# A change to a kernel

A Trainium2 kernel in raw Bass. Each change is traced through the code before it is run; then its result is given, and at the end why.

## The inputs

From the reference program:

~~~python
D_MODEL = 1024
BATCH = 1
SEQ = 256
DEPTH = 2
M_HEADS = 4
M_HEAD_DIM = 64
M_WIDTH = M_HEADS * M_HEAD_DIM
A_HEADS = 8
A_HEAD_DIM = 64
A_WIDTH = A_HEADS * A_HEAD_DIM
S_GROUPS = 16
S_GROUP_DIM = 16
S_WIDTH = S_GROUPS * S_GROUP_DIM
S_STATE = 64
D_MIX = M_WIDTH + A_WIDTH + S_WIDTH
CONV_K = 4
M_CHUNK = 64
MOBA_BLOCK = 256
MOBA_TOPK = 3
MOBA_QCHUNK = 32
ROPE_THETA = 500000.0
ROPE_DIM = A_HEAD_DIM // 4
N_GROUPS = 4
EXPERTS_PER_GROUP = 8
N_EXPERTS = N_GROUPS * EXPERTS_PER_GROUP
EXPERT_TOPK = 2
D_EXPERT = 512
DISPATCH_BLOCK = 128
EPS = 1e-6
COL_SIZES = [M_WIDTH, M_WIDTH, M_WIDTH, M_WIDTH, M_HEADS, M_HEADS,
             A_WIDTH, A_WIDTH, A_WIDTH,
             S_WIDTH]
D_IN = int(sum(COL_SIZES))
COL_SPLITS = [int(c) for c in np.cumsum(COL_SIZES)[:-1]]
kernel_name = "hymba_style_mlstm_moba_s5_hmoe"
F32 = jnp.float32
~~~

The reference program's inputs, by name, type and shape:

~~~text
x: float32 [1, 256, 1024]
norm1_g: float32 [2, 1024]
w_in: float32 [2, 1024, 2824]
m_bias_i: float32 [2, 4]
m_bias_f: float32 [2, 4]
m_conv_w: float32 [2, 4, 512]
m_conv_b: float32 [2, 512]
m_out_g: float32 [2, 4, 64]
a_q_g: float32 [2, 64]
a_k_g: float32 [2, 64]
a_out_g: float32 [2, 8, 64]
s_a_re: float32 [2, 16, 64]
s_a_im: float32 [2, 16, 64]
s_b_re: float32 [2, 16, 64, 16]
s_b_im: float32 [2, 16, 64, 16]
s_c_re: float32 [2, 16, 16, 64]
s_c_im: float32 [2, 16, 16, 64]
s_d: float32 [2, 16, 16]
s_log_dt: float32 [2, 16]
s_glu_w: float32 [2, 256, 256]
s_glu_b: float32 [2, 256]
s_out_g: float32 [2, 16, 16]
w_out: float32 [2, 1024, 1024]
norm2_g: float32 [2, 1024]
r_group_w: float32 [2, 1024, 4]
r_group_b: float32 [2, 4]
r_expert_w: float32 [2, 1024, 32]
r_expert_b: float32 [2, 32]
e_w_gate: float32 [2, 32, 1024, 512]
e_w_up: float32 [2, 32, 1024, 512]
e_w_down: float32 [2, 32, 512, 1024]
~~~

## The kernel

This version passes the check below. Parts that the changes do not touch are left out, as marked.

~~~python
from contextlib import ExitStack
import numpy as np
import concourse.bass as bass
from concourse import mybir
L = 2
T = 256
D = 1024
P = 128
NT = T // P
KD = D // P
DIN = 2824
MH, AH, HD = 4, 8, 64
SG, SH, SS = 16, 16, 64
ST = SG * SS // P
# ... lines 15 to 23 left out
TURN = 6.283185
ROUND = 12582912.0
# ... lines 26 to 32 left out
C_IDENT = 0
# ... lines 34 to 38 left out
C_T = 768
# ... lines 40 to 46 left out
NC = C_MHALF + 2
R_CW, R_CB, R_MG, R_AG, R_SG, R_SD, R_GB, R_LR, R_LI, R_DT = 0, 16, 20, 22, 26, 28, 30, 32, 40, 48
NR = 56
# ... lines 50 to 71 left out
def build(nc, out, consts, x, norm1_g, w_in, m_bias_i, m_bias_f, m_conv_w, m_conv_b, m_out_g, a_q_g, a_k_g, a_out_g,
          s_a_re, s_a_im, s_b_re, s_b_im, s_c_re, s_c_im, s_d, s_log_dt, s_glu_w, s_glu_b, s_out_g, w_out, norm2_g,
          r_group_w, r_group_b, r_expert_w, r_expert_b, e_w_gate, e_w_up, e_w_down):
    with ExitStack() as ctx:
        def sb(name, shape, dt=F32):
            return ctx.enter_context(nc.sbuf_tensor(name, shape, dt))
        def sem(name):
            return ctx.enter_context(nc.semaphore(name))
        ring = sb("ring", [P, 3, 8192])
        flat = ring[:, :, :].rearrange("p q n -> p (q n)")
        cst = sb("cst", [P, NC])
# ... lines 83 to 85 left out
        mixT = sb("mixT", [P, KD, T])
        rows = sb("rows", [R_DT, P])
        ldt = sb("ldt", [ST, 2 + P])
        pc = sb("pc", [P, NR])
# ... lines 90 to 95 left out
        qk = sb("qk", [P, NT, 2, 512])
        qkT = sb("qkT", [P, 2, 4, T])
        av = sb("av", [P, NT, 512])
        scr = sb("scr", [P, 1024])
        conv = sb("conv", [P, 4, T + 3])
        qkm = sb("qkm", [P, 4, T])
        vm = sb("vm", [P, NT, T])
        so = sb("so", [P, NT, T])
        tab = sb("tab", [P, 2, ST, T])
        uT = sb("uT", [P, 2, T])
        bT = sb("bT", [P, 4, P])
        cT = sb("cT", [P, 4, P])
# ... lines 108 to 110 left out
        before = sb("before", [1, 2])
        idx = sb("idx", [P, 2, NT, 8], U32)
        gain = av[:, :, :].rearrange("p a n -> p (a n)")
        bmat = bc[:, 0, :, :].rearrange("p r (i h) -> p r i h", h=SH)
# ... lines 115 to 117 left out
        rnd = mixT[:, 0:4, :]
        bu = xs[:, 0, :].rearrange("p (b c t) -> p b c t", b=2, c=2)
        zz = xs[:, 1, :].rearrange("p (b c t) -> p b c t", b=2, c=2)
# ... lines 121 to 134 left out
        PS = ctx.enter_context(nc.psum_tensor("PS", [P, 8, 512], F32))
        ident = cst[:, C_IDENT:C_IDENT + P]
        ones = cst[:, C_ONES:C_ONES + P]
        eps = cst[:, C_EPS:C_EPS + 1]
# ... lines 139 to 162 left out
        s_bb = sem("B_discrete")
        s_bTp = sem("B_turned")
        s_bT = sem("BT_ready")
        s_dt = sem("steps_exponent")
# ... lines 167 to 173 stand in the diff
        s_cvz = sem("conv_zeros")
        s_cy = sem("conv_done")
        s_ce = sem("conv_exp")
# ... lines 177 to 179 left out
        s_aq = sem("aqk_copied")
        s_av = sem("av_ready")
# ... lines 182 to 196 left out
        s_mixm = sem("m_mixed")
# ... lines 198 to 201 left out
        s_qT = sem("qkT_ready")
# ... lines 203 to 213 left out
        s_bup = sem("bu_product")
        s_bu = sem("bu_copied")
        s_wi = sem("w_im")
        s_zi = sem("z_scanned")
        s_xr = sem("state_re")
        s_xi = sem("state_im")
        s_y = sem("y_product")
# ... lines 221 to 260 left out
        def wait_product(eng, product, n):
            s, per, c = product
            eng.wait_ge(s, n * per + c)
# ... lines 264 to 266 left out
        mag, phih, phil, dtc, fr, fi, den, t0, t1 = (sc(8 + 8 * i) for i in range(9))
        emt = small[:, 80:88].rearrange("p (j h) -> p j h", j=NT)
        aT = small[:, 88:104].rearrange("p (j w h) -> p j w h", j=NT, w=2)
        mden = small[:, 104:112].rearrange("p (j h) -> p j h", j=NT)
# ... lines 271 to 314 left out
            return ap[bass.ds(l, 1)]
        block = ctx.enter_context(nc.Block())
        def wait_apart(eng, s, value):
# ... lines 318 to 323 stand in the diff
            h0 = (0, 4, 1, 5)[u - 2]
            return 1, T, range(h0, h0 + 3, 2)
        def load_small(eng, l):
            eng.dma_start(gain, at(norm1_g, l)[0:1, :].broadcast_to([P, D])).then_inc(s_gain[0], 16)
            n = 0
            def par(dst, src):
                nonlocal n
                n += 1
                eng.dma_start(dst, src).then_inc(s_par, 16)
            def row(r, src, k):
                par(rows[r:r + k, :], src)
            row(R_LR, at(s_a_re, l).rearrange("l (i a) s -> (l i) (a s)", a=2), ST)
            row(R_LI, at(s_a_im, l).rearrange("l (i a) s -> (l i) (a s)", a=2), ST)
# ... lines 337 to 339 left out
            row(R_MG, at(m_out_g, l).rearrange("l (c h) d -> (l c) (h d)", h=2), 2)
# ... lines 341 to 344 left out
            for r, (b, c) in enumerate(((s_b_re, s_c_re), (s_b_im, s_c_im))):
                par(bmat[:, r], at(b, l).rearrange("l (i a) s h -> (l a s) i h", a=2))
# ... lines 347 to 350 left out
            par(qkg[:, 0, :], at(a_q_g, l).broadcast_to([P, HD]))
            par(qkg[:, 1, :], at(a_k_g, l).broadcast_to([P, HD]))
            par(rw[:, :, 0:4], at(r_group_w, l).rearrange("l (p k) n -> (l p) k n", k=KD))
            par(rw[:, :, 4:36], at(r_expert_w, l).rearrange("l (p k) n -> (l p) k n", k=KD))
            par(rb[:, 0:4], at(r_group_b, l).broadcast_to([P, 4]))
# ... lines 356 to 358 left out
        def _(sp):
# ... lines 360 to 406 left out
            with sp.Fori(0, L - 1) as l:
                layer(l, False)
            layer(L - 1, True)
# ... lines 410 to 415 stand in the diff
            def rsqrt_rows(n):
                pool.wait_ge(s_ss, n + 1)
                pool.tensor_tensor(rs, ss, cst[:, C_MHALF:C_MHALF + 2], ALU.pow).then_inc(s_rs, 1)
# ... lines 419 to 448 stand in the diff
                    if i >= 2:
                        pool.wait_ge(s_xr, ST * l + (i - 1))
                    pool.tensor_tensor(ptmp[:, 0, :], tab[:, 0, i, :], bu[:, b, 1, :], ALU.mult)
                    pool.tensor_tensor(ptmp[:, 1, :], tab[:, 1, i, :], bu[:, b, 0, :], ALU.mult)
                    pool.drain()
                    pool.tensor_tensor(zz[:, b, 1, :], ptmp[:, 0, :], ptmp[:, 1, :], ALU.subtract).then_inc(s_wi, 1)
                    pool.drain()
                def turn_out(i):
                    b = i % 2
                    pool.wait_ge(s_zi, ST * l + (i + 1))
                    pool.tensor_tensor(ptmp[:, 0, :], tab[:, 1, i, :], zz[:, b, 0, :], ALU.mult)
                    pool.tensor_tensor(ptmp[:, 1, :], tab[:, 0, i, :], zz[:, b, 1, :], ALU.mult)
                    pool.drain()
                    pool.tensor_tensor(bu[:, b, 1, :], ptmp[:, 0, :], ptmp[:, 1, :], ALU.add).then_inc(s_xi, 1)
                    pool.drain()
                pool.wait_ge(s_tab, 2 * l + 1)
                turn_in(0)
                for i in range(ST):
                    if i + 1 == ST // 2:
                        pool.wait_ge(s_tab, 2 * l + 2)
                    if i + 1 < ST:
                        turn_in(i + 1)
                    turn_out(i)
                wait_apart(pool, s_pv, 6 * l + 6)
                pool.dma_start(gain, at(norm2_g, l)[0:1, :].broadcast_to([P, D])).then_inc(s_gain[1], 16)
                rsqrt_rows(2 * l + 1)
        @block.scalar
        def _(act):
            def slots(S, n):
                act.wait_ge(S.gath, n + 1)
                act.copy(xTe, PS[:, 0:2, :].rearrange("p b n -> p (b n)")).then_inc(S.xte, 1)
                wait_product(act, S.gate, n)
                act.activation(es, PS[:, 2, :], ACT.Exp, scale=-1.0).then_inc(S.eg, 1)
                act.wait_ge(S.hps, n + 1)
                act.copy(hTe, PS[:, 4, :]).then_inc(S.hte, 1)
                wait_product(act, S.down, n)
                act.copy(Y, PS[:, 6:8, :].rearrange("p b n -> p (b n)")).then_inc(S.ys, 1)
            def half_turned(n, j):
                for b in (1, 3):
                    act.wait_ge(s_xT, 8 * n + 4 * j + b + 1)
                    act.copy(hT[:, 2 * b:2 * b + 2, :].rearrange("p k t -> p (k t)"), PS[:, b, :]).then_inc(s_hTa, 1)
            act.dma_start(cst[:, :], consts).then_inc(s_cst, 16)
            act.dma_start(xres[:, :, :], x_v).then_inc(s_x, 16)
            act.wait_ge(s_cst, 16)
            with act.Fori(0, L) as l:
                half_turned(l, 0)
                act.wait_ge(s_pc, l + 1)
                act.activation(dtc, pc[:, R_DT:R_DT + ST], ACT.Exp).then_inc(s_dt, 1)
                act.wait_ge(s_lr, l + 1)
                act.activation(mag, t0, ACT.Exp).then_inc(s_mag, 1)
                act.wait_ge(s_pj, 12 * l + 1)
                act.copy(uT[:, :, :].rearrange("p a n -> p (a n)"), PS[:, 0, :]).then_inc(s_uT, 1)
                act.wait_ge(s_cvz, l + 1)
                for c in range(2):
                    act.wait_ge(s_pj, 12 * l + (3 + c))
                    act.copy(conv[:, 2 * c:2 * c + 2, 3:T + 3],
                             PS[:, 2 + c, :].rearrange("p (a t) -> p a t", a=2)).then_inc(s_cv, 1)
                act.wait_ge(s_cTp, l + 1)
                act.copy(cT[:, :, :].rearrange("p a n -> p (a n)"), PS[:, 5, :]).then_inc(s_cT, 1)
# ... lines 508 to 511 left out
                for j in range(NT):
                    act.wait_ge(s_pj, 12 * l + (5 + j))
                    act.copy(vm[:, j, :], PS[:, j, 0:256]).then_inc(s_vm, 1)
                    act.activation(so[:, j, :], PS[:, j, 256:512], ACT.Exp, scale=-1.0).then_inc(s_oe, 1)
                act.wait_ge(s_cy, l + 1)
                act.activation(scr[:, :], qkm[:, :, :].rearrange("p c t -> p (c t)"), ACT.Exp,
                               scale=-1.0).then_inc(s_ce, 1)
                for a in range(2):
# ... lines 520 to 525 stand in the diff
                    return act.activation(out_, out_, ACT.Exp, scale=-0.5)
                def copy_bu(i):
                    act.wait_ge(s_bup, ST * l + (i + 1))
                    if i >= 2:
                        act.wait_ge(s_y, ST * l + (i - 1))
# ... lines 531 to 536 stand in the diff
                        act.wait_ge(s_pm, MH * l + (h - 1))
                    act.activation(dec[:, h % 2, 0:256], PS[:, 4, 0:256], ACT.Exp, bias=aT[:, 0, 0, h:h + 1])
                    act.activation(dec[:, h % 2, 256:384], PS[:, 4, 256:384], ACT.Exp,
                                   bias=aT[:, 1, 0, h:h + 1]).then_inc(s_de, 1)
# ... lines 541 to 561 stand in the diff
                    if u >= 2:
                        act.wait_ge(s_pTp, 6 * l + (u - 1))
                    for i, h in enumerate(hs):
                        last = act.activation(prob[:, u % 2, w * i:w * i + w], PS[:, u % 2, w * i:w * i + w], ACT.Exp,
# ... lines 566 to 572 stand in the diff
                act.wait_ge(s_ge, l + 1)
                act.activation(scr[:, 512:1024], scr[:, 512:1024], ACT.Exp, scale=-1.5957691216057308).then_inc(s_gx, 1)
                act.wait_ge(s_glu, l + 1)
                for c in range(2):
                    last = act.activation(scr[:, 512 + T * c:512 + T * c + T], PS[:, 6, T * c:T * c + T], ACT.Exp,
                                          bias=ngb[:, c:c + 1], scale=-1.0)
                last.then_inc(s_glx, 1)
                act.wait_ge(s_ym, l + 1)
                act.activation(scr[:, 512:1024], PS[:, 7, :], ACT.Ln, bias=eps)
                act.drain()
                act.activation(scr[:, 512:1024], scr[:, 512:1024], ACT.Exp, scale=-0.5).then_inc(s_yr, 1)
# ... lines 584 to 596 left out
        def _(dve):
# ... lines 598 to 645 left out
            def bcast(ap, n):
                return ap.unsqueeze(len(ap.shape)).broadcast_to(list(ap.shape) + [n])
            dve.wait_ge(s_cst, 16)
            dve.wait_ge(s_x, 16)
            with dve.Fori(0, L) as l:
                dve.wait_ge(s_par, l * (16 * NPAR) + 16 * NPAR)
                V.tensor_copy(ldt[:, 2:2 + P].rearrange("i (a s) -> i a s", a=2),
                              ldt[:, 0:2].unsqueeze(2).broadcast_to([ST, 2, SS])).then_inc(s_dr, 1)
                norm_rows(2 * l, l, 0)
                dve.wait_ge(s_pcp, l + 1)
                V.tensor_copy(pc[:, :], PS[:, 4, 0:NR]).then_inc(s_pc, 1)
                V.drain()
                cm = scr[:, 0:512].rearrange("p (r c a s) -> p r c a s", r=2, c=2, a=2)
                msk = cst[:, C_CMASK:C_CMASK + P].rearrange("p (a s) -> p a s", a=2)
                for r, sign in enumerate((1.0, -1.0)):
                    for c in range(2):
                        last = V.scalar_tensor_tensor(cm[:, r, c], msk, sign,
                                                      cmat[:, r, c, :].unsqueeze(1).broadcast_to([P, 2, SS]),
                                                      ALU.mult, ALU.mult)
                last.then_inc(s_cm, 1)
                V.tensor_scalar(ngb, pc[:, R_GB:R_GB + 2], -1.0, None, ALU.mult)
                lr, li = pc[:, R_LR:R_LR + ST], pc[:, R_LI:R_LI + ST]
                dve.wait_ge(s_dt, l + 1)
                V.tensor_tensor(t0, lr, dtc, ALU.mult).then_inc(s_lr, 1)
                V.tensor_tensor(t1, li, dtc, ALU.mult)
                V.drain()
                V.tensor_scalar(t1, t1, 0.15915494309189535, None, ALU.mult)
                V.drain()
                V.tensor_scalar(phih, t1, ROUND, -ROUND, ALU.add, ALU.add)
                V.drain()
                V.tensor_tensor(t1, t1, phih, ALU.subtract)
                V.drain()
                V.tensor_scalar(phih, t1, GRID, -GRID, ALU.add, ALU.add)
                V.drain()
                V.tensor_tensor(phil, t1, phih, ALU.subtract).then_inc(s_phi, 1)
                dve.wait_ge(s_pj, 12 * l + 2)
                gf, gn, gl, gB, ga, gM = (gr[:, i, :] for i in range(6))
                V.tensor_scalar(gf, PS[0:MH, 1, 256:512], bi[:, 1:2], None, ALU.add)
# ... lines 684 to 689 stand in the diff
                    V.tensor_scalar(qkm[:, c, :], conv[:, c, 0:T], pc[:, R_CW + c:R_CW + c + 1],
                                    pc[:, R_CB + c:R_CB + c + 1], ALU.mult, ALU.add)
                for k in range(1, 4):
# ... lines 693 to 695 left out
                    for c in range(4):
                        last = V.scalar_tensor_tensor(qkm[:, c, :], conv[:, c, k:k + T],
                                                      pc[:, R_CW + 4 * k + c:R_CW + 4 * k + c + 1], qkm[:, c, :],
# ... lines 699 to 701 left out
                V.scalar_tensor_tensor(gf, gf, 0.0, gl, ALU.min, ALU.subtract)
                V.drain()
                V.tensor_tensor_scan(gB, cst[0:MH, C_ONES:C_ONES + 1].broadcast_to([MH, T]), gf, 0.0, ALU.mult, ALU.add)
                V.drain()
                V.tensor_tensor(ga, ga, gB, ALU.subtract)
# ... lines 707 to 709 left out
                V.scalar_tensor_tensor(gB, gB, -1.0, gM, ALU.mult, ALU.subtract)
                V.tensor_scalar(gM, gM, -1.0, None, ALU.mult).then_inc(s_gm, 1)
                dve.wait_ge(s_ce, l + 1)
                qf = qkm[:, :, :].rearrange("p c t -> p (c t)")
                V.tensor_scalar(scr[:, :], scr[:, :], 1.0, None, ALU.add)
                V.drain()
                V.reciprocal(scr[:, :], scr[:, :])
                V.drain()
                V.tensor_tensor(qf, qf, scr[:, :], ALU.mult).then_inc(s_qkm, 1)
                dve.wait_ge(s_oe, 2 * l + 2)
                sf = so[:, :, :].rearrange("p j n -> p (j n)")
                V.tensor_scalar(sf, sf, 1.0, None, ALU.add)
                V.drain()
# ... lines 723 to 728 stand in the diff
                        V.tensor_tensor(scr[:, 0:512], qk[:, j, a, :], qk[:, j, a, :], ALU.mult)
                        V.drain()
                        last = V.tensor_reduce(qss[:, j, a, :], scr[:, 0:512].rearrange("p (h d) -> p h d", h=AH), X,
# ... lines 732 to 737 stand in the diff
                        dve.wait_ge(s_qr, l + 1)
                    v = qk[:, j, a, :].rearrange("p (h d) -> p h d", h=AH)
                    V.tensor_tensor(v, v, bcast(qss[:, j, a, :], HD), ALU.mult)
                    V.drain()
                    V.tensor_tensor(v, v, qkg[:, a, :].unsqueeze(1).broadcast_to([P, AH, HD]), ALU.mult)
                    V.drain()
                    cs = cst[:, C_COS + 8 * j:C_COS + 8 * j + 8].unsqueeze(1).broadcast_to([P, AH, 8])
                    sn = cst[:, C_SIN + 8 * j:C_SIN + 8 * j + 8].unsqueeze(1).broadcast_to([P, AH, 8])
                    w = scr[:, 0:256].rearrange("p (n h d) -> p n h d", n=4, h=AH)
                    V.tensor_tensor(w[:, 0], v[:, :, 0:8], cs, ALU.mult)
                    V.tensor_tensor(w[:, 1], v[:, :, 8:16], sn, ALU.mult)
                    V.tensor_tensor(w[:, 2], v[:, :, 8:16], cs, ALU.mult)
                    V.tensor_tensor(w[:, 3], v[:, :, 0:8], sn, ALU.mult)
                    V.drain()
# ... lines 752 to 806 stand in the diff
                V.tensor_copy(mden, PS[:, 5, 384:392].rearrange("p (j h) -> p j h", j=NT))
                V.drain()
                V.scalar_tensor_tensor(mden, mden, -1.0, mden, ALU.mult, ALU.max)
                V.drain()
                V.tensor_tensor(mden, mden, emt, ALU.max)
                V.drain()
# ... lines 813 to 829 stand in the diff
                hf_ = qkm[:, 0:2, :].rearrange("p c n -> p (c n)")
                V.tensor_tensor(hf_, hf_, sf, ALU.mult).then_inc(s_hm, 1)
# ... lines 832 to 864 stand in the diff
                    dve.wait_ge(s_as, 6 * l + (u + 1))
                    V.tensor_reduce(m, PS[:, u % 2, :].rearrange("p (h k) -> p h k", k=w), X, ALU.max)
# ... lines 867 to 873 left out
                def heads(j):
                    dve.wait_ge(s_pv, 6 * l + (2 if j == 0 else 6))
                    dve.wait_ge(s_pr, 6 * l + (2 if j == 0 else 6))
                    V.reciprocal(ars[:, j, :], ars[:, j, :])
                    V.drain()
                    o = qk[:, j, 0, :].rearrange("p (h d) -> p h d", h=AH)
                    V.tensor_tensor(o, PS[:, 4 + j, :].rearrange("p (h d) -> p h d", h=AH), bcast(ars[:, j, :], HD), ALU.mult)
                    V.drain()
                    V.tensor_tensor(scr[:, 512:1024], qk[:, j, 0, :], qk[:, j, 0, :], ALU.mult)
                    V.drain()
                    V.tensor_reduce(oss[:, j, :], scr[:, 512:1024].rearrange("p (h d) -> p h d", h=AH), X,
# ... lines 885 to 920 stand in the diff
                    for i in range(2):
                        last = V.tensor_scalar(mixT[:, 2 + 2 * c + i, :], PS[:, 2 + c, T * i:T * i + T],
                                               pc[:, R_AG + 2 * c + i:R_AG + 2 * c + i + 1], None, ALU.mult)
                    last.then_inc(s_mixa, 1)
                dve.wait_ge(s_y, ST * l + ST)
                dve.wait_ge(s_xi, ST * l + ST)
                y_, e_ = scr[:, 0:512], scr[:, 512:1024]
                for c in range(2):
                    V.scalar_tensor_tensor(y_[:, T * c:T * c + T], uT[:, c, :], pc[:, R_SD + c:R_SD + c + 1],
# ... lines 930 to 939 left out
                V.reciprocal(e_, e_)
# ... lines 941 to 945 left out
                V.reciprocal(e_, e_)
# ... lines 947 to 973 left out
                V.tensor_tensor(pex, lg[:, :, 0:4], gmx[:, :, 0:1].broadcast_to([P, NT, 4]), ALU.subtract).then_inc(s_rg, 1)
# ... lines 975 to 987 left out
                V.tensor_tensor(dif, emx[:, :, 1:2], emx[:, :, 0:1], ALU.subtract).then_inc(s_rv, 1)
# ... lines 989 to 1057 left out
        def _(pe):
# ... lines 1059 to 1133 left out
            with pe.Fori(0, L) as l:
# ... lines 1135 to 1137 left out
                pe.transpose(PS[:, 4, R_DT:NR], ldt[:, 2:2 + P], ident[0:ST, 0:ST]).then_inc(s_pcp, 1)
# ... lines 1139 to 1182 left out
                def decay(h):
                    if h == 0:
                        pe.wait_ge(s_gT, l + 1)
                    else:
                        pe.wait_ge(s_de, MH * l + h)
                    for o, t0_, n in ((0, 0, T), (T, P, P)):
                        pe.matmul(PS[:, 4, o:o + n], cst[0:MH, C_SEL + P * h:C_SEL + P * h + P],
                                  gr[:, 5, t0_:t0_ + n], start=True, stop=False)
                        last = pe.matmul(PS[:, 4, o:o + P], mqk, ident, start=False, stop=True)
                    last.then_inc(s_dp, 1)
                def score(h):
                    r = slice(64 * (h % 2), 64 * (h % 2) + 64)
                    for o, s0, t0_, n in ((0, 0, 0, T), (T, P, P, P)):
                        last = pe.matmul(PS[:, 5, o:o + n], qkm[r, 2 + h // 2, s0:s0 + P], qkm[r, h // 2, t0_:t0_ + n],
                                         start=True, stop=True)
                    last.then_inc(s_sp, 1)
                def turn_b():
                    pe.wait_ge(s_bb, l + 1)
                    for i in range(4):
                        last = pe.transpose(PS[:, 6, P * i:P * i + P], scr[:, 512 + P * i:512 + P * i + P], ident)
                    last.then_inc(s_bTp, 1)
                def bu_product(i):
                    r = slice(32 * (i % 4), 32 * (i % 4) + 32)
                    if i == 0:
                        pe.wait_ge(s_bT, l + 1)
                    else:
                        pe.wait_ge(s_bu, ST * l + i)
                    for c in range(2):
                        last = pe.matmul(PS[:, 6, T * c:T * c + T], bT[r, 2 * c + i // 4, :], uT[r, i // 4, :],
                                         start=True, stop=True)
                    last.then_inc(s_bup, 1)
                def v_part(h):
# ... lines 1215 to 1217 left out
                    if h % 2 == 0:
                        pe.wait_ge(s_aq, 4 * l + (j + 1))
                    for k in range(4 * (h % 2), 4 * (h % 2) + 4):
                        last = pe.matmul(PS[:, 2 + j, :], hT[:, k, P * j:P * j + P], wchunk(5)[:, k, 0:512],
# ... lines 1222 to 1242 stand in the diff
                        pe.matmul(dst(1), pm[:, P:T], rhs(0), start=True, stop=False)
                        last = pe.matmul(dst(1), pm[:, T:T + P], rhs(1), start=False, stop=True)
# ... lines 1245 to 1257 stand in the diff
                                  qkT[r, 1, h // 2, 0:w], start=True, stop=False)
                        last = pe.matmul(PS[:, u % 2, w * i + w - P:w * i + w], ident, mqk, start=False, stop=True)
                    last.then_inc(s_as, 1)
# ... lines 1261 to 1288 stand in the diff
                        pe.wait_ge(s_pT, 6 * l + (u - 1))
                    for i in range(4):
                        last = pe.transpose(PS[:, 2 + u % 2, P * i:P * i + P], prob[:, u % 2, P * i:P * i + P], ident)
                    last.then_inc(s_pTp, 1)
                def values(u):
                    j, w, hs = unit(u)
                    pe.wait_ge(s_pT, 6 * l + (u + 1))
                    for i, h in enumerate(hs):
                        for k in range(w // P):
# ... lines 1298 to 1333 stand in the diff
                        for j in range(NT):
                            o = T * i + P * j
                            last = pe.transpose(PS[:, 2 + c, o:o + P], qk[:, j, 0, P * (2 * c + i):P * (2 * c + i) + P],
                                                ident)
                    last.then_inc(s_onT, 1)
                def out_part(j, ks):
                    for n2 in range(2):
                        for k in ks:
                            last = pe.matmul(PS[:, 2 * j + n2, :], mixT[:, k, P * j:P * j + P],
# ... lines 1343 to 1348 left out
                for co in range(2):
                    for ci in range(2):
                        last = pe.matmul(PS[:, 6, T * co:T * co + T], gluw[:, ci, P * co:P * co + P],
                                         scr[:, T * ci:T * ci + T], start=ci == 0, stop=ci == 1)
# ... lines 1353 to 1355 left out
                for c in range(2):
                    last = pe.matmul(PS[:, 7, T * c:T * c + T], cst[:, C_BLK:C_BLK + P], scr[:, 512 + T * c:512 + T * c + T],
# ... lines 1358 to 1376 left out
                pe.matmul(PS[0:1, 1, P:P + MAXU], euc, ident[:, 0:MAXU], start=True, stop=True).then_inc(s_eup, 1)
# ... lines 1378 to 1404 left out
~~~

## The check

Each version is built for the chip and then run in the instruction-level simulator with its race detector on. The run must end, and the outputs must be finite and agree with the reference within bounds. A version can fail by a data race, a semaphore race, a deadlock, NaN or inf, wrong values, a read of memory that it has not written, or a refusal by the build. The simulator fills memory that was never written with NaN and refuses most reads of bytes that still belong to an earlier tile.

## Change 1, to the kernel above

~~~diff
--- before.py
+++ after.py
@@ -167,7 +167,8 @@
         s_lr = sem("decay_exponents")
         s_mag = sem("decays_ready")
         s_phi = sem("turns_ready")
-        s_frac = sem("phases_ready")
+        s_fracv = sem("phases_by_vector")
+        s_frac = sem("phases_by_gpsimd")
         s_tab = sem("tables_ready")
         s_uT = sem("uT_ready")
         s_cv = sem("conv_filled")
@@ -318,6 +319,7 @@
             value = eng.to_reg(value)
             eng.wait_ge(s_cst, 16)
             eng.wait_ge(s, value)
+        QK_BANK = (1, 2, 3, 1)
         def unit(u):
             if u < 2:
                 return 0, P, range(u, AH, 2)
@@ -410,6 +412,28 @@
             sp.wait_ge(s_xf, L + 1)
             sp.dma_start(out_v, xres[:, :, :]).then_inc(s_out, 16)
             sp.wait_ge(s_out, 16)
+        def phases(eng, hf, tmp):
+            r = slice(4 * hf, 4 * hf + 4)
+            tt = cst[:, C_T:C_T + T].unsqueeze(1).broadcast_to([P, 4, T])
+            s, c = tab[:, 1, r, :], tab[:, 0, r, :]
+            eng.tensor_tensor(s, tt, phih[:, r].unsqueeze(2).broadcast_to([P, 4, T]), ALU.mult)
+            eng.drain()
+            eng.tensor_scalar(c, s, ROUND, -ROUND, ALU.add, ALU.add)
+            eng.drain()
+            eng.tensor_tensor(s, s, c, ALU.subtract)
+            eng.tensor_tensor(tmp, tt, phil[:, r].unsqueeze(2).broadcast_to([P, 4, T]), ALU.mult)
+            eng.drain()
+            eng.tensor_tensor(s, s, tmp, ALU.add)
+            eng.drain()
+            eng.tensor_scalar(c, s, ROUND, -ROUND, ALU.add, ALU.add)
+            eng.drain()
+            eng.tensor_tensor(s, s, c, ALU.subtract)
+            eng.drain()
+            eng.tensor_scalar(c, s, 0.25, None, ALU.add)
+            eng.drain()
+            eng.tensor_scalar(tmp, c, ROUND, -ROUND, ALU.add, ALU.add)
+            eng.drain()
+            return eng.tensor_tensor(c, c, tmp, ALU.subtract)
         @block.gpsimd
         def _(pool):
             pool.wait_ge(s_cst, 16)
@@ -419,30 +443,7 @@
             with pool.Fori(0, L) as l:
                 rsqrt_rows(2 * l)
                 pool.wait_ge(s_phi, l + 1)
-                for hf in range(2):
-                    r = slice(4 * hf, 4 * hf + 4)
-                    tt = cst[:, C_T:C_T + T].unsqueeze(1).broadcast_to([P, 4, T])
-                    s, c = tab[:, 1, r, :], tab[:, 0, r, :]
-                    if hf == 1:
-                        pool.wait_ge(s_frac, 2 * l + 1)
-                    pool.tensor_tensor(s, tt, phih[:, r].unsqueeze(2).broadcast_to([P, 4, T]), ALU.mult)
-                    pool.drain()
-                    pool.tensor_scalar(c, s, ROUND, -ROUND, ALU.add, ALU.add)
-                    pool.drain()
-                    pool.tensor_tensor(s, s, c, ALU.subtract)
-                    pool.tensor_tensor(rnd, tt, phil[:, r].unsqueeze(2).broadcast_to([P, 4, T]), ALU.mult)
-                    pool.drain()
-                    pool.tensor_tensor(s, s, rnd, ALU.add)
-                    pool.drain()
-                    pool.tensor_scalar(c, s, ROUND, -ROUND, ALU.add, ALU.add)
-                    pool.drain()
-                    pool.tensor_tensor(s, s, c, ALU.subtract)
-                    pool.drain()
-                    pool.tensor_scalar(c, s, 0.25, None, ALU.add)
-                    pool.drain()
-                    pool.tensor_scalar(rnd, c, ROUND, -ROUND, ALU.add, ALU.add)
-                    pool.drain()
-                    pool.tensor_tensor(c, c, rnd, ALU.subtract).then_inc(s_frac, 1)
+                phases(pool, 1, rnd).then_inc(s_frac, 1)
                 def turn_in(i):
                     b = i % 2
                     pool.wait_ge(s_bu, ST * l + (i + 1))
@@ -520,6 +521,12 @@
                     for j in range(NT):
                         act.wait_ge(s_pj, 12 * l + (7 + 2 * a + j))
                         act.copy(qk[:, j, a, :], PS[:, 2 * (1 - a) + j, :]).then_inc(s_aq, 1)
+                    if a == 0:
+                        for hf, ready in enumerate((s_fracv, s_frac)):
+                            r = slice(4 * hf, 4 * hf + 4)
+                            act.wait_ge(ready, l + 1)
+                            act.activation(tab[:, 0, r, :], tab[:, 0, r, :], ACT.Sin, scale=TURN)
+                            act.activation(tab[:, 1, r, :], tab[:, 1, r, :], ACT.Sin, scale=TURN).then_inc(s_tab, 1)
                 def rms(out_, in_, w):
                     act.activation(out_, in_, ACT.Ln, bias=eps, scale=1.0 / w)
                     act.drain()
@@ -531,6 +538,9 @@
                     act.copy(bu[:, i % 2, :, :].rearrange("p c t -> p (c t)"), PS[:, 6, :]).then_inc(s_bu, 1)
                 act.wait_ge(s_gT, l + 1)
                 act.activation(emt, aT[:, :, 1, :], ACT.Exp).then_inc(s_fl, 1)
+                act.wait_ge(s_bTp, l + 1)
+                act.copy(bT[:, :, :].rearrange("p a n -> p (a n)"), PS[:, 6, :]).then_inc(s_bT, 1)
+                copy_bu(0)
                 for h in range(MH):
                     act.wait_ge(s_dp, MH * l + (h + 1))
                     if h >= 2:
@@ -541,21 +551,13 @@
                     if h == 0:
                         act.wait_ge(s_qn, l + 1)
                         rms(qss, qss, HD).then_inc(s_qr, 1)
-                    if h == 1:
-                        for hf in range(2):
-                            r = slice(4 * hf, 4 * hf + 4)
-                            act.wait_ge(s_frac, 2 * l + (hf + 1))
-                            act.activation(tab[:, 0, r, :], tab[:, 0, r, :], ACT.Sin, scale=TURN)
-                            act.activation(tab[:, 1, r, :], tab[:, 1, r, :], ACT.Sin, scale=TURN).then_inc(s_tab, 1)
-                act.wait_ge(s_bTp, l + 1)
-                act.copy(bT[:, :, :].rearrange("p a n -> p (a n)"), PS[:, 6, :]).then_inc(s_bT, 1)
-                copy_bu(0)
+                    copy_bu(1 + h)
                 for j in range(NT):
                     act.wait_ge(s_pj, 12 * l + (11 + j))
                     act.copy(av[:, j, :], PS[:, 2 + j, :]).then_inc(s_av, 1)
-                copy_bu(1)
                 act.wait_ge(s_msq, l + 1)
                 rms(mss, mss, HD).then_inc(s_mrs, 1)
+                copy_bu(5)
                 for u in range(6):
                     j, w, hs = unit(u)
                     act.wait_ge(s_mx, 6 * l + (u + 1))
@@ -566,7 +568,8 @@
                                               bias=amx[:, j, h:h + 1], scale=0.125,
                                               accum_out=ars[:, j, h:h + 1])
                     last.then_inc(s_pr, 1)
-                    copy_bu(2 + u)
+                    if u in (1, 2):
+                        copy_bu(5 + u)
                 for j in range(NT):
                     act.wait_ge(s_osq, 2 * l + (j + 1))
                     rms(oss[:, j, :], oss[:, j, :], HD).then_inc(s_ors, 1)
@@ -684,6 +687,8 @@
                 V.tensor_scalar(ga, PS[0:MH, 1, 0:256], bi[:, 0:1], None, ALU.add)
                 V.drain()
                 V.scalar_tensor_tensor(gn, gf, -1.0, gf, ALU.mult, ALU.min).then_inc(s_gf, 1)
+                phases(V, 0, qkm[:, :, :]).then_inc(s_fracv, 1)
+                V.drain()
                 for c in range(4):
                     if c % 2 == 0:
                         dve.wait_ge(s_cv, 2 * l + (c // 2 + 1))
@@ -723,6 +728,68 @@
                 V.reciprocal(sf, sf)
                 dve.wait_ge(s_gTp, l + 1)
                 V.tensor_copy(aT.rearrange("p j w h -> p (j w h)"), PS[:, 4, 0:16]).then_inc(s_gT, 1)
+                va, vb = scr[:, 0:256], scr[:, 256:512]
+                def turn_in(i):
+                    b = i % 2
+                    dve.wait_ge(s_bu, ST * l + (i + 1))
+                    if i >= 2:
+                        dve.wait_ge(s_xi, ST * l + (i - 1))
+                    V.tensor_tensor(va, tab[:, 0, i, :], bu[:, b, 0, :], ALU.mult)
+                    V.tensor_tensor(vb, tab[:, 1, i, :], bu[:, b, 1, :], ALU.mult)
+                    V.drain()
+                    V.tensor_tensor(zz[:, b, 0, :], va, vb, ALU.add)
+                    V.drain()
+                    V.tensor_tensor_scan(zz[:, b, 0, :], mag[:, i:i + 1].broadcast_to([P, T]), zz[:, b, 0, :], 0.0,
+                                         ALU.mult, ALU.add)
+                def turn_out(i):
+                    b = i % 2
+                    dve.wait_ge(s_wi, ST * l + (i + 1))
+                    V.tensor_tensor_scan(zz[:, b, 1, :], mag[:, i:i + 1].broadcast_to([P, T]), zz[:, b, 1, :], 0.0,
+                                         ALU.mult, ALU.add).then_inc(s_zi, 1)
+                    V.drain()
+                    V.tensor_tensor(va, tab[:, 0, i, :], zz[:, b, 0, :], ALU.mult)
+                    V.tensor_tensor(vb, tab[:, 1, i, :], zz[:, b, 1, :], ALU.mult)
+                    V.drain()
+                    V.tensor_tensor(bu[:, b, 0, :], va, vb, ALU.subtract).then_inc(s_xr, 1)
+                    V.drain()
+                def discrete_b():
+                    dve.wait_ge(s_tab, 2 * l + 2)
+                    dve.wait_ge(s_mag, l + 1)
+                    are, aim = scr[:, 0:8], scr[:, 8:16]
+                    V.tensor_tensor(are, mag, tab[:, 0, :, 1], ALU.mult)
+                    V.tensor_tensor(aim, mag, tab[:, 1, :, 1], ALU.mult)
+                    V.tensor_tensor(den, lr, lr, ALU.mult)
+                    V.tensor_tensor(t1, li, li, ALU.mult)
+                    V.drain()
+                    V.tensor_scalar(are, are, -1.0, None, ALU.add)
+                    V.tensor_tensor(den, den, t1, ALU.add)
+                    V.drain()
+                    V.reciprocal(den, den)
+                    V.tensor_tensor(fr, are, lr, ALU.mult)
+                    V.tensor_tensor(fi, aim, lr, ALU.mult)
+                    V.tensor_tensor(t0, aim, li, ALU.mult)
+                    V.tensor_tensor(t1, are, li, ALU.mult)
+                    V.drain()
+                    V.tensor_tensor(fr, fr, t0, ALU.add)
+                    V.tensor_tensor(fi, fi, t1, ALU.subtract)
+                    V.drain()
+                    V.tensor_tensor(fr, fr, den, ALU.mult)
+                    V.tensor_tensor(fi, fi, den, ALU.mult)
+                    V.drain()
+                    bb = scr[:, 512:1024].rearrange("p (r i a h) -> p r i a h", r=2, i=ST, a=2)
+                    pp = scr[:, 0:512].rearrange("p (n i h) -> p n i h", n=4, i=ST)
+                    V.memset(scr[:, 512:1024], 0.0)
+                    V.tensor_tensor(pp[:, 0], bmat[:, 0], bcast(fr, SH), ALU.mult)
+                    V.tensor_tensor(pp[:, 1], bmat[:, 1], bcast(fi, SH), ALU.mult)
+                    V.tensor_tensor(pp[:, 2], bmat[:, 1], bcast(fr, SH), ALU.mult)
+                    V.tensor_tensor(pp[:, 3], bmat[:, 0], bcast(fi, SH), ALU.mult)
+                    V.drain()
+                    for a in range(2):
+                        r = slice(64 * a, 64 * a + 64)
+                        V.tensor_tensor(bb[r, 0, :, a, :], pp[r, 0], pp[r, 1], ALU.subtract)
+                        last = V.tensor_tensor(bb[r, 1, :, a, :], pp[r, 2], pp[r, 3], ALU.add)
+                    last.then_inc(s_bb, 1)
+                discrete_b()
                 for a in range(2):
                     for j in range(NT):
                         dve.wait_ge(s_aq, 4 * l + (2 * a + j + 1))
@@ -732,6 +799,7 @@
                                                ALU.add)
                         V.drain()
                 last.then_inc(s_qn, 1)
+                turn_in(0)
                 def rotated(n):
                     a, j = n // 2, n % 2
                     if n == 0:
@@ -752,55 +820,22 @@
                     V.tensor_tensor(v[:, :, 0:8], w[:, 0], w[:, 1], ALU.subtract)
                     V.tensor_tensor(v[:, :, 8:16], w[:, 2], w[:, 3], ALU.add).then_inc(s_qkn, 1)
                     V.drain()
-                def discrete_b():
-                    dve.wait_ge(s_tab, 2 * l + 2)
-                    dve.wait_ge(s_mag, l + 1)
-                    are, aim = scr[:, 0:8], scr[:, 8:16]
-                    V.tensor_tensor(are, mag, tab[:, 0, :, 1], ALU.mult)
-                    V.tensor_tensor(aim, mag, tab[:, 1, :, 1], ALU.mult)
-                    V.tensor_tensor(den, lr, lr, ALU.mult)
-                    V.tensor_tensor(t1, li, li, ALU.mult)
-                    V.drain()
-                    V.tensor_scalar(are, are, -1.0, None, ALU.add)
-                    V.tensor_tensor(den, den, t1, ALU.add)
-                    V.drain()
-                    V.reciprocal(den, den)
-                    V.tensor_tensor(fr, are, lr, ALU.mult)
-                    V.tensor_tensor(fi, aim, lr, ALU.mult)
-                    V.tensor_tensor(t0, aim, li, ALU.mult)
-                    V.tensor_tensor(t1, are, li, ALU.mult)
-                    V.drain()
-                    V.tensor_tensor(fr, fr, t0, ALU.add)
-                    V.tensor_tensor(fi, fi, t1, ALU.subtract)
-                    V.drain()
-                    V.tensor_tensor(fr, fr, den, ALU.mult)
-                    V.tensor_tensor(fi, fi, den, ALU.mult)
-                    V.drain()
-                    bb = scr[:, 512:1024].rearrange("p (r i a h) -> p r i a h", r=2, i=ST, a=2)
-                    pp = scr[:, 0:512].rearrange("p (n i h) -> p n i h", n=4, i=ST)
-                    V.memset(scr[:, 512:1024], 0.0)
-                    V.tensor_tensor(pp[:, 0], bmat[:, 0], bcast(fr, SH), ALU.mult)
-                    V.tensor_tensor(pp[:, 1], bmat[:, 1], bcast(fi, SH), ALU.mult)
-                    V.tensor_tensor(pp[:, 2], bmat[:, 1], bcast(fr, SH), ALU.mult)
-                    V.tensor_tensor(pp[:, 3], bmat[:, 0], bcast(fi, SH), ALU.mult)
-                    V.drain()
-                    for a in range(2):
-                        r = slice(64 * a, 64 * a + 64)
-                        V.tensor_tensor(bb[r, 0, :, a, :], pp[r, 0], pp[r, 1], ALU.subtract)
-                        last = V.tensor_tensor(bb[r, 1, :, a, :], pp[r, 2], pp[r, 3], ALU.add)
-                    last.then_inc(s_bb, 1)
                 for h in range(MH):
                     dve.wait_ge(s_de, MH * l + (h + 1))
                     dve.wait_ge(s_sp, MH * l + (h + 1))
                     if h >= 1:
                         dve.wait_ge(s_np, MH * l + h)
                     else:
-                        dve.wait_ge(s_frac, 2 * l + 2)
+                        dve.wait_ge(s_frac, l + 1)
                     V.scalar_tensor_tensor(pm, PS[:, 5, 0:384], 0.125, dec[:, h % 2, :], ALU.mult,
                                            ALU.mult).then_inc(s_pm, 1)
                     rotated(h)
-                    if h == 1:
-                        discrete_b()
+                    if h + 1 < MH:
+                        if h == 0:
+                            turn_in(1)
+                        turn_out(h)
+                        if h > 0:
+                            turn_in(h + 1)
                 dve.wait_ge(s_np, MH * l + MH)
                 V.memset(conv[:, :, 0:3], 0.0).then_inc(s_cvz, 1)
                 dve.wait_ge(s_fl, l + 1)
@@ -813,17 +848,19 @@
                 V.reciprocal(mden, mden)
                 V.drain()
                 hm = qkm[:, 0:2, :].rearrange("p c (h d) -> p c h d", h=MH)
-                V.tensor_tensor(hm, PS[:, 7, :].rearrange("p (j h d) -> p j h d", j=NT, h=MH), bcast(mden, HD), ALU.mult)
+                V.tensor_tensor(hm, PS[:, 0, :].rearrange("p (j h d) -> p j h d", j=NT, h=MH), bcast(mden, HD), ALU.mult)
                 V.drain()
                 V.tensor_tensor(scr[:, 0:512].rearrange("p (j h d) -> p j h d", j=NT, h=MH), hm, hm, ALU.mult)
                 V.drain()
                 V.tensor_reduce(mss, scr[:, 0:512].rearrange("p (j h d) -> p j h d", j=NT, h=MH), X,
                                 ALU.add).then_inc(s_msq, 1)
+                turn_out(3)
                 for n in range(4):
                     a, j = n // 2, n % 2
                     dve.wait_ge(s_qTp, 4 * l + (n + 1))
                     V.tensor_copy(qkT[:, a, :, P * j:P * j + P],
-                                  PS[:, n, :].rearrange("p (c t) -> p c t", c=4)).then_inc(s_qT, 1)
+                                  PS[:, QK_BANK[n], :].rearrange("p (c t) -> p c t", c=4)).then_inc(s_qT, 1)
+                turn_in(4)
                 dve.wait_ge(s_mrs, l + 1)
                 V.tensor_tensor(hm, hm, bcast(mss, HD), ALU.mult)
                 V.drain()
@@ -832,33 +869,9 @@
                 def mix_m():
                     dve.wait_ge(s_hmT, l + 1)
                     for c in range(2):
-                        last = V.tensor_scalar(mixT[:, c, :], PS[:, 7, T * c:T * c + T], pc[:, R_MG + c:R_MG + c + 1],
+                        last = V.tensor_scalar(mixT[:, c, :], PS[:, 0, T * c:T * c + T], pc[:, R_MG + c:R_MG + c + 1],
                                                None, ALU.mult)
                     last.then_inc(s_mixm, 1)
-                va, vb = scr[:, 0:256], scr[:, 256:512]
-                def turn_in(i):
-                    b = i % 2
-                    dve.wait_ge(s_bu, ST * l + (i + 1))
-                    if i >= 2:
-                        dve.wait_ge(s_xi, ST * l + (i - 1))
-                    V.tensor_tensor(va, tab[:, 0, i, :], bu[:, b, 0, :], ALU.mult)
-                    V.tensor_tensor(vb, tab[:, 1, i, :], bu[:, b, 1, :], ALU.mult)
-                    V.drain()
-                    V.tensor_tensor(zz[:, b, 0, :], va, vb, ALU.add)
-                    V.drain()
-                    V.tensor_tensor_scan(zz[:, b, 0, :], mag[:, i:i + 1].broadcast_to([P, T]), zz[:, b, 0, :], 0.0,
-                                         ALU.mult, ALU.add)
-                def turn_out(i):
-                    b = i % 2
-                    dve.wait_ge(s_wi, ST * l + (i + 1))
-                    V.tensor_tensor_scan(zz[:, b, 1, :], mag[:, i:i + 1].broadcast_to([P, T]), zz[:, b, 1, :], 0.0,
-                                         ALU.mult, ALU.add).then_inc(s_zi, 1)
-                    V.drain()
-                    V.tensor_tensor(va, tab[:, 0, i, :], zz[:, b, 0, :], ALU.mult)
-                    V.tensor_tensor(vb, tab[:, 1, i, :], zz[:, b, 1, :], ALU.mult)
-                    V.drain()
-                    V.tensor_tensor(bu[:, b, 0, :], va, vb, ALU.subtract).then_inc(s_xr, 1)
-                    V.drain()
                 def maxima(u):
                     j, w, hs = unit(u)
                     m = amx[:, j, hs.start:hs.stop:2]
@@ -885,36 +898,27 @@
                                     ALU.add).then_inc(s_osq, 1)
                     dve.wait_ge(s_ors, 2 * l + (j + 1))
                     V.tensor_tensor(o, o, bcast(oss[:, j, :], HD), ALU.mult).then_inc(s_on, 1)
-                turn_in(0)
-                turn_in(1)
+                turn_out(4)
+                mix_m()
                 maxima(0)
-                turn_out(0)
-                mix_m()
-                turn_out(1)
                 maxima(1)
-                turn_in(2)
+                turn_in(5)
                 turned(0)
-                turn_in(3)
-                turn_out(2)
+                turn_out(5)
                 turned(1)
-                turn_out(3)
                 maxima(2)
-                turn_in(4)
+                turn_in(6)
                 maxima(3)
-                turn_out(4)
+                turn_out(6)
                 turned(2)
-                turn_in(5)
+                turn_in(7)
                 maxima(4)
                 turned(3)
-                turn_out(5)
+                turn_out(7)
                 maxima(5)
                 turned(4)
                 turned(5)
-                turn_in(6)
                 heads(0)
-                turn_in(7)
-                turn_out(6)
-                turn_out(7)
                 heads(1)
                 for c in range(2):
                     dve.wait_ge(s_onT, 2 * l + (c + 1))
@@ -1222,21 +1226,32 @@
                                          start=k == 0, stop=k == KD - 1)
                     if h % 2 == 1:
                         last.then_inc(s_pj, 1)
+                def y_product(i):
+                    m = 32 * (i % 4)
+                    pe.wait_ge(s_xr, ST * l + (i + 1))
+                    pe.wait_ge(s_xi, ST * l + (i + 1))
+                    for c in range(2):
+                        last = pe.matmul(PS[m:m + 32, 7, T * (i // 4):T * (i // 4) + T], cT[:, 2 * c + i // 4, m:m + 32],
+                                         bu[:, i % 2, c, :], start=c == 0, stop=c == 1)
+                    last.then_inc(s_y, 1)
+                turn_b()
                 decay(0)
                 pe.wait_ge(s_qkm, l + 1)
                 pe.wait_ge(s_cT, l + 1)
                 score(0)
+                bu_product(0)
                 pe.wait_ge(s_vm, 2 * l + 2)
                 for h in range(MH):
                     if h + 1 < MH:
                         decay(h + 1)
                     v_part(h)
-                    if h == 2:
-                        turn_b()
-                    if h == 3:
-                        bu_product(0)
+                    if h >= 1:
+                        y_product(h - 1)
+                    bu_product(h + 1)
+                    if h == 0:
+                        pe.wait_ge(s_aq, 4 * l + 3)
                     pe.wait_ge(s_pm, MH * l + (h + 1))
-                    for dst, rhs in ((lambda j: PS[:, 7, T * j + HD * h:T * j + HD * h + HD],
+                    for dst, rhs in ((lambda j: PS[:, 0, T * j + HD * h:T * j + HD * h + HD],
                                       lambda s: vm[:, s, HD * h:HD * h + HD]),
                                      (lambda j: PS[:, 5, 384 + MH * j + h:385 + MH * j + h], lambda s: ones[:, 0:1])):
                         pe.matmul(dst(0), pm[:, 0:P], rhs(0), start=True, stop=True)
@@ -1245,13 +1260,13 @@
                     last.then_inc(s_np, 1)
                     if h + 1 < MH:
                         score(h + 1)
-                bu_product(1)
                 def scores(u):
                     j, w, hs = unit(u)
                     if u >= 2:
                         pe.wait_ge(s_pr, 6 * l + (u - 1))
                     else:
                         pe.wait_ge(s_qT, 4 * l + 4)
+                        pe.wait_ge(s_mixm, l + 1)
                     for i, h in enumerate(hs):
                         r = slice(64 * (h % 2), 64 * (h % 2) + 64)
                         pe.matmul(PS[:, u % 2, w * i:w * i + w], qkT[r, 0, h // 2, P * j:P * j + P],
@@ -1261,28 +1276,20 @@
                 for n in range(4):
                     a, j = n // 2, n % 2
                     pe.wait_ge(s_qkn, 4 * l + (n + 1))
-                    if n >= 2:
-                        pe.wait_ge(s_av, 2 * l + (n - 1))
+                    if n == 3:
+                        pe.wait_ge(s_qT, 4 * l + 1)
+                    elif n > 0:
+                        pe.wait_ge(s_av, 2 * l + n)
                     for c in range(4):
-                        last = pe.transpose(PS[:, n, P * c:P * c + P], qk[:, j, a, P * c:P * c + P], ident)
+                        last = pe.transpose(PS[:, QK_BANK[n], P * c:P * c + P], qk[:, j, a, P * c:P * c + P], ident)
                     last.then_inc(s_qTp, 1)
-                scores(0)
-                scores(1)
+                y_product(3)
+                bu_product(5)
                 pe.wait_ge(s_hm, l + 1)
                 for c in range(2):
                     for j in range(NT):
-                        last = pe.transpose(PS[:, 7, T * c + P * j:T * c + P * j + P], qkm[:, j, P * c:P * c + P], ident)
+                        last = pe.transpose(PS[:, 0, T * c + P * j:T * c + P * j + P], qkm[:, j, P * c:P * c + P], ident)
                 last.then_inc(s_hmT, 1)
-                def y_product(i):
-                    m = 32 * (i % 4)
-                    if i == 0:
-                        pe.wait_ge(s_mixm, l + 1)
-                    pe.wait_ge(s_xr, ST * l + (i + 1))
-                    pe.wait_ge(s_xi, ST * l + (i + 1))
-                    for c in range(2):
-                        last = pe.matmul(PS[m:m + 32, 7, T * (i // 4):T * (i // 4) + T], cT[:, 2 * c + i // 4, m:m + 32],
-                                         bu[:, i % 2, c, :], start=c == 0, stop=c == 1)
-                    last.then_inc(s_y, 1)
                 def turn_probs(u):
                     pe.wait_ge(s_pr, 6 * l + (u + 1))
                     if u >= 2:
@@ -1298,36 +1305,30 @@
                             last = pe.matmul(PS[:, 4 + j, HD * h:HD * h + HD], probT[:, u % 2, w * i + P * k:w * i + P * k + P],
                                              av[:, k, HD * h:HD * h + HD], start=k == 0, stop=k == w // P - 1)
                     last.then_inc(s_pv, 1)
-                y_product(0)
-                bu_product(2)
-                y_product(1)
-                bu_product(3)
+                scores(0)
+                scores(1)
+                y_product(4)
+                bu_product(6)
                 turn_probs(0)
                 values(0)
-                y_product(2)
-                bu_product(4)
+                y_product(5)
+                bu_product(7)
                 turn_probs(1)
                 values(1)
                 scores(2)
                 scores(3)
-                y_product(3)
-                bu_product(5)
+                y_product(6)
                 turn_probs(2)
                 values(2)
                 scores(4)
-                y_product(4)
-                bu_product(6)
                 turn_probs(3)
                 values(3)
                 scores(5)
-                y_product(5)
-                bu_product(7)
+                y_product(7)
                 turn_probs(4)
                 values(4)
                 turn_probs(5)
                 values(5)
-                y_product(6)
-                y_product(7)
                 pe.wait_ge(s_on, 2 * l + 2)
                 for c in range(2):
                     for i in range(2):
~~~

### Trace

1. Hunks in order.
- `s_frac` is split: `s_fracv` for VectorE, `s_frac` for GpSimd, one increment per layer each.
- `QK_BANK = (1, 2, 3, 1)`.
- New `phases(eng, hf, tmp)`; writes `tab[:, :, 4hf:4hf+4]` and `tmp`.
- GpSimd runs only half 1, with `rnd`.
- ScalarE: the Sin passes move into `a == 0` of the qk copies. The `bT` copy and `copy_bu(0)` move before the h loop, `copy_bu(1+h)` goes inside it, then 5, 6, 7.
- VectorE: `phases(V, 0, qkm)` comes before the convolution. `discrete_b` and `turn_in/out` move earlier. mLSTM reads move from bank 7 to 0, and qT copies use `QK_BANK`.
- TensorE: `turn_b`, `bu_product`, `y_product` move earlier. Numerator and hm transposes go to bank 0. New waits on `s_aq`, `s_qT`, `s_mixm`; the `s_mixm` wait leaves `y_product`.

2. Counts per layer. `s_frac` and `s_fracv` rise once, and all waits read `l + 1`. `s_tab` rises twice. `copy_bu` runs 0, 1..4, 5, then u=1 gives 6 and u=2 gives 7: eight. `bu_product` runs 0, 1..4, 5, 6, 7. `y_product` runs 0..2, 3, 4..7. VectorE `turn_in`: 0, 1 (h=0), 2, 3, 4..7; `turn_out`: 0..2, 3, 4..7. All equal ST = 8.

3. `phases` on VectorE. `qkm` is [P, 4, T], the shape `tmp` needs, and it is written before it is read. All operands are SBUF from partition 0. It reads `phih` in the first product and `phil` in the fourth instruction. The neighbours before are `phil = t1 - phih`, the bank 1 reads, a `V.drain()`, and the `gn` instruction, so both are drained. A drain follows the call before the convolution overwrites `qkm`. Last layer's TensorE reads of `qkm` precede `s_hmT`, which VectorE waited on in `mix_m`. Last layer's GpSimd reads of `tab` end at `s_xi` = 8, which VectorE waited on.

4. Deadlock before the h loop? The ScalarE Sin needs `s_fracv`, raised by VectorE after `s_pj` 2, and `s_frac`, raised after `s_phi`; neither depends on later ScalarE work. `discrete_b` waits `s_tab` 2 and precedes the `s_aq` waits; the a=1 copies need only `s_pj` 9, 10. `turn_b` needs `s_bb`, `decay(0)` needs `s_gT` from earlier. ScalarE copies `bT`, TensorE runs `bu_product(0)`, `copy_bu(0)` releases `turn_in(0)`. `s_qn` precedes it. The chain runs forward.

5. Deadlock in the loop?
- h=0: TensorE `decay(1)` needs `s_de` 1; `bu_product(1)` needs `s_bu` 1; then `s_pm` 1. ScalarE: exp, rms (`s_qn`), `copy_bu(1)`. VectorE: `pm`, `rotated(0)`, `turn_in(1)`, `turn_out(0)`. GpSimd `turn_in(0)` gives `s_wi` 1, `turn_in(1)`, `turn_out(0)` after `s_zi` 1.
- h=1: `y_product(0)` has `s_xr` 1 and `s_xi` 1; `bu_product(2)`; `copy_bu(2)` needs `s_y` 1. VectorE `pm` needs `s_de` 2, `s_sp` 2, `s_np` 1, none behind `y_product(0)`. `turn_in(2)` needs `s_bu` 3.
- h=3: `y_product(2)` needs `s_xi` 3. GpSimd at i=2 runs `turn_in(3)` first, needing `s_bu` 4, so `bu_product(3)` (h=2) and `s_y` 2 (h=2). Both are earlier.
- `y_product(3)` needs `s_xi` 4: GpSimd `turn_in(4)` needs `s_bu` 5 from `copy_bu(4)` at h=3. `s_zi` 4 comes from `turn_out(3)` after `s_msq`. `copy_bu(5)` needs `s_bup` 6 and `s_y` 4, both before TensorE's `s_hm` wait.
- VectorE `turn_out(4)` needs `s_wi` 5, then `mix_m`; `scores(0)` follows. `y_product(4)` needs GpSimd `turn_in(5)`, hence `s_bu` 6, available.
- `y_product(5)` needs `s_xi` 6, so GpSimd `turn_in(6)` and `s_bu` 7. `copy_bu(6)` follows u=1, needing `maxima(1)` and `s_y` 5, both earlier. `s_xr` 6 comes from `turn_out(5)` after `turned(0)`.
- `y_product(6)` needs GpSimd `turn_in(7)`, `s_bu` 8: `copy_bu(7)` after u=2 needs `scores(2)`, `maxima(2)`, `s_y` 6. All precede.
- `y_product(7)` needs `turn_out(7)`, after `maxima(4)` and `turned(3)`, fed by `scores(4)` and `turn_probs(3)`, issued earlier. No cycle.

6. `scr`. `discrete_b` overwrites it after VectorE's own `qf * scr`; several drains lie between. ScalarE's exp into it is covered by `s_ce`. TensorE's read of `cm` is covered: `s_cTp`, the ScalarE `cT` copy, then `s_ce` later. After `last.then_inc(s_bb, 1)` no drain stands before `scr[:, 0:512] = qk * qk`, which overwrites `pp` just read. Is that a race? It is write after read on one engine; the old code had `pm` and `rotated(2)` between. The Trainium skill, VectorE: DVE Perf Modes, measures stale data for read after write without a wait, and says nothing of this direction. The queue is in order, so the reads stream first; whether the detector flags it remains open. `turn_in(0)` follows a drain, and leaves a scan on `zz` only. `turn_b` reads 512:1024, next written in `heads`, long after `s_bu`.

7. `bu`/`zz` alias `xs`, which the hT transposes read; those precede `bu_product(0)` on TensorE, and `copy_bu(0)` waits `s_bup`. `bu[:, b]` overwrite by `copy_bu(i)` waits `s_y` i-1.

8. Bank 0. The ScalarE copy a=1, j=0 reads bank `2*(1-1)+0` = 0 and is increment 3 of `s_aq`; `pe.wait_ge(s_aq, 4 * l + 3)` precedes the first numerator write. VectorE reads after `s_np` 4. The hm transposes wait `s_hm`, `mix_m` waits `s_hmT`, and `scores(0)` waits `s_mixm`.

9. Banks 1 to 3. n=0 writes bank 1, last read by `s_aq` increment 4; `s_qkn` follows VectorE's wait on `s_aq` 4. n=1, 2 write banks 2, 3 after `s_av` 1, 2. n=3 reuses bank 1 after `s_qT` 1. `scores` wait `s_qT` 4, before `turn_probs` writes 2 and 3. `s_av` needs `s_pj` 11, 12 from `v_part`, and comes after `copy_bu(4)` on ScalarE, whose needs lie inside the loop.

10. Bank 6. `turn_b` now writes it first, after `s_bb`. Lines 1139 to 1182 are left out, so an earlier use of bank 6 there cannot be checked; printed ScalarE reads before `s_tab` and VectorE reads before `s_bb` are covered by `s_bb`. `bu_product(0)` waits `s_bT`, later ones `s_bu` i.

11. Bank 7 is left to `y_product`. Each quadrant m gets i and i+4 in separate columns. The Trainium skill, PSUM — Partial Sum Buffer, states that a starting matmul clears bits, not data, so group i is finished and kept. Numerator groups in bank 0 are issued whole, with no foreign start between. The dropped `s_mixm` wait guarded hm in bank 7, which has moved. `y_product(0)` lies behind `s_xr`, well after any earlier reader. `cT` is covered by the `s_cT` wait.

12. Weighing. Counts agree, no wait cycle appears, and every moved bank has its guard. The riskiest new access is the numerator write to bank 0, closed by `pe.wait_ge(s_aq, 4 * l + 3)`. The open point is the undrained overwrite of `pp` in step 6, possible as a reported race but not certain. The forecast is a pass.

Verdict before the run: it passes the check (chance of passing: 66 in 100).

### Result

The version failed with a data race.

~~~text
RaceCondition: Single-core race (core 0)
WRITE(scr) without proper synchronization with prior op READ(scr) which is DVE instruction #87, but this WRITE is only synchronized with DVE instructions through #86.
Prior Instruction I-1106 : DVE TensorTensor out=[dt.float32@scr_set+512:[[1024, 64], [32, 8], [1, 16]]] in=[dt.float32@scr_set:[[1024, 64], [1, 128]], dt.float32@scr_set+128:[[1024, 64], [1, 128]]] op=AluOpType.subtract 
Current Instruction I-1115 : DVE TensorTensor wait:S[aqk_copied]>=R[DVE_tmp_1112] out=[dt.float32@scr_set:[[1024, 128], [1, 512]]] in=[dt.float32@qk_set:[[2048, 128], [1, 512]], dt.float32@qk_set:[[2048, 128], [1, 512]]] op=AluOpType.mult 
~~~

## Trying a fix

Step 6 left this point open. I-1106, DVE instruction #87, is the `a == 0` subtract reading `pp` at `scr` 0 and 128; I-1115 is the `qk` square writing `scr[:, 0:512]`, synchronized only through #86. `discrete_b` therefore needs a drain after its last read.

~~~diff
--- before.py
+++ after.py
@@ -790,4 +790,5 @@
                         last = V.tensor_tensor(bb[r, 1, :, a, :], pp[r, 2], pp[r, 3], ALU.add)
                     last.then_inc(s_bb, 1)
+                    V.drain()
                 discrete_b()
                 for a in range(2):
~~~

The drain puts all four `bb` instructions before the first `qk` square, so the overwrite of `pp` is ordered. The other moved uses of `scr`, in `turn_in`, `turn_out`, `rotated` and the `mss` block, already have a drain between the last read and the next write. No count or space changes, and `s_bb` rises before the drain, so no wait cycle is added. A later race on a view in left-out lines remains the main risk. Chance of passing: 82 in 100.

The patched version passed the check.

The pass confirms that the one drain closes the reported race and that the check finds no second fault behind it; the patched version was not run on a chip. It cures the fault by ordering the four readers of `pp` before the first square. The early `discrete_b()` and the rest of the change stay.

## Why change 1 failed

The rule comes from the message: for the race detector, VectorE's queue order does not order a write after an earlier read. In the passing kernel `discrete_b()` ran at `h == 1`, and two drains in `rotated(2)` came before its write to `scr[:, 0:256]`. Chip harm is not shown. By the model of held instructions in the Trainium skill (VectorE: DVE Perf Modes), the square would start only when every earlier Vector instruction has finished, because it starts at partition 0 and the instruction before it starts at partition 64. If that model holds here, a chip already kept this order, and the drain states it in a form that the detector counts.

The trace in hindsight. Step 6 named the exact pair, then softened it: "The queue is in order, so the reads stream first". For the detector, issue order is not enough. Step 6 was also wrong that the cited page says nothing of this direction: its model of held instructions bears on the pair. Step 12 then forecast a pass with the point still open.

The printed code showed the convention: the same square loop puts `V.drain()` after `tensor_reduce` reads `scr[:, 0:512]`, before the next trip overwrites it, and `turn_out` ends with a drain before `va` and `vb` are rewritten. Step 6 noted `rotated(2)` in the old order but not that its two drains were the protection; the patched version puts one drain back in their place.

One harmless slip stands in step 6: "several drains lie between" `qf * scr` and `discrete_b`, but only one printed `V.drain()` stands before the first write, to `scr[:, 0:8]`; it suffices. The counts of step 2 hold.

To carry over. When a raw Bass change moves a block on VectorE, check whether its last reads of a shared scratch buffer are separated from the first write of its new successor by a drain, or by a semaphore wait that covers those reads, and list the drains that stood there in the old order. Check its own first writes against the reads of its new predecessor in the same way. The square here did carry a wait, on `s_aq`, but that wait did not cover the reads of `pp`. A VectorE write over bytes that an earlier VectorE compute instruction read, and that the writing instruction does not itself read, is reported as a race when it has neither.
